# Cross-attention in the fused layer: where the memory tokens' RMS factor is applied, and the unit dependencies around it

A Trainium2 kernel in Tile, reviewed for correctness before it was run.

## The reference

~~~python
import math
import jax, jax.numpy as jnp
from jax import lax
import numpy as np
D_MODEL = 1024
BATCH = 1
SEQ = 256
DEPTH = 1
HEAD_DIM = 128
MOBA_HEADS = 6
MOBA_BLOCK = 256
MOBA_TOPK = 3
MOBA_QCHUNK = 32
GMLP_GROUPS = 6
GMLP_GROUP_DIM = 128
GMLP_CHUNK = 128
XATTN_HEADS = 4
MEM_LEN = 256
ROPE_THETA = 500000.0
ROT_DIM = HEAD_DIM // 4
EPS = 1e-6
A_WIDTH = MOBA_HEADS * HEAD_DIM
B_WIDTH = GMLP_GROUPS * GMLP_GROUP_DIM
C_WIDTH = XATTN_HEADS * HEAD_DIM
IN_SPLITS = (A_WIDTH, A_WIDTH, A_WIDTH, A_WIDTH, B_WIDTH, B_WIDTH, B_WIDTH, C_WIDTH, C_WIDTH, D_MODEL, D_MODEL, D_MODEL)
IN_WIDTH = 4 * A_WIDTH + 3 * B_WIDTH + 2 * C_WIDTH + 3 * D_MODEL
kernel_name = "hybrid_moba_gmlp_xattn_gated_layer"
def rms_norm(x, g):
    xf = x.astype(jnp.float32)
    y = xf * lax.rsqrt(jnp.mean(xf * xf, axis=-1, keepdims=True) + EPS)
    return (y * g.astype(jnp.float32)).astype(x.dtype)
def layer_norm(x, g):
    xf = x.astype(jnp.float32)
    mu = jnp.mean(xf, axis=-1, keepdims=True)
    var = jnp.mean(jnp.square(xf - mu), axis=-1, keepdims=True)
    return ((xf - mu) * lax.rsqrt(var + EPS) * g.astype(jnp.float32)).astype(x.dtype)
def split_cols(t, widths):
    offs, acc = [], 0
    for w in widths[:-1]:
        acc += w
        offs.append(acc)
    return jnp.split(t, offs, axis=-1)
def partial_rope(x, pos):
    half = ROT_DIM // 2
    inv_freq = ROPE_THETA ** (-jnp.arange(0, ROT_DIM, 2, dtype=jnp.float32) / ROT_DIM)
    ang = pos.astype(jnp.float32)[:, None] * inv_freq[None, :]
    cos = jnp.cos(ang)[None, :, None, :].astype(x.dtype)
    sin = jnp.sin(ang)[None, :, None, :].astype(x.dtype)
    x1, x2, rest = x[..., :half], x[..., half:ROT_DIM], x[..., ROT_DIM:]
    return jnp.concatenate([x1 * cos - x2 * sin, x2 * cos + x1 * sin, rest], axis=-1)
def moba_attention(q, k, v):
    B, S, H, dh = q.shape
    n_blocks = -(-S // MOBA_BLOCK)
    k_sel_n = min(MOBA_TOPK, n_blocks)
    pad = n_blocks * MOBA_BLOCK - S
    scale = HEAD_DIM ** -0.5
    qh = jnp.transpose(q, (0, 2, 1, 3))
    kh = jnp.pad(jnp.transpose(k, (0, 2, 1, 3)), ((0, 0), (0, 0), (0, pad), (0, 0)))
    vh = jnp.pad(jnp.transpose(v, (0, 2, 1, 3)), ((0, 0), (0, 0), (0, pad), (0, 0)))
    k_blk = kh.reshape(B, H, n_blocks, MOBA_BLOCK, dh)
    v_blk = vh.reshape(B, H, n_blocks, MOBA_BLOCK, dh)
    k_mean = jnp.mean(k_blk.astype(jnp.float32), axis=3)
    b_ix = jnp.arange(B)[:, None, None, None]
    h_ix = jnp.arange(H)[None, :, None, None]
    blk_ids = jnp.arange(n_blocks)
    def chunk_fn(c):
        start = c * MOBA_QCHUNK
        qc = lax.dynamic_slice_in_dim(qh, start, MOBA_QCHUNK, axis=2)
        pos_q = start + jnp.arange(MOBA_QCHUNK)
        own = start // MOBA_BLOCK
        bs = jnp.einsum('bhqd,bhnd->bhqn', qc.astype(jnp.float32), k_mean)
        bs = jnp.where((blk_ids < own)[None, None, None, :], bs, -jnp.inf)
        _, sel_idx = lax.top_k(bs, k_sel_n)
        sel_valid = sel_idx < own
        k_sel = k_blk[b_ix, h_ix, sel_idx]
        v_sel = v_blk[b_ix, h_ix, sel_idx]
        lg_sel = jnp.einsum('bhqd,bhqkpd->bhqkp', qc, k_sel).astype(jnp.float32) * scale
        lg_sel = jnp.where(sel_valid[..., None], lg_sel, -jnp.inf)
        lg_sel = lg_sel.reshape(B, H, MOBA_QCHUNK, k_sel_n * MOBA_BLOCK)
        k_own = lax.dynamic_index_in_dim(k_blk, own, axis=2, keepdims=False)
        v_own = lax.dynamic_index_in_dim(v_blk, own, axis=2, keepdims=False)
        key_pos = own * MOBA_BLOCK + jnp.arange(MOBA_BLOCK)
        causal = key_pos[None, :] <= pos_q[:, None]
        lg_own = jnp.einsum('bhqd,bhpd->bhqp', qc, k_own).astype(jnp.float32) * scale
        lg_own = jnp.where(causal[None, None], lg_own, -jnp.inf)
        p = jax.nn.softmax(jnp.concatenate([lg_sel, lg_own], axis=-1), axis=-1).astype(v.dtype)
        p_sel = p[..., :k_sel_n * MOBA_BLOCK].reshape(B, H, MOBA_QCHUNK, k_sel_n, MOBA_BLOCK)
        p_own = p[..., k_sel_n * MOBA_BLOCK:]
        return (jnp.einsum('bhqkp,bhqkpd->bhqd', p_sel, v_sel)
                + jnp.einsum('bhqp,bhpd->bhqd', p_own, v_own))
    out = lax.map(chunk_fn, jnp.arange(S // MOBA_QCHUNK))
    return jnp.transpose(out, (1, 0, 3, 2, 4)).reshape(B, S, H * dh)
def gmlp_spatial_gate(u, v, ln_g, w_spatial, b_spatial):
    B, S, _ = v.shape
    vn = layer_norm(v, ln_g).reshape(B, S // GMLP_CHUNK, GMLP_CHUNK, GMLP_GROUPS, GMLP_GROUP_DIM)
    w_causal = jnp.tril(w_spatial)
    mixed = jnp.einsum('gts,bnsgd->bntgd', w_causal, vn) + jnp.transpose(b_spatial)[None, None, :, :, None]
    return u * mixed.reshape(B, S, B_WIDTH)
def memory_cross_attention(q, mem_n, w_mem_kv):
    B, S, _ = q.shape
    M = mem_n.shape[1]
    mk, mv = jnp.split(mem_n @ w_mem_kv, 2, axis=-1)
    qh = q.reshape(B, S, XATTN_HEADS, HEAD_DIM)
    kh = mk.reshape(B, M, XATTN_HEADS, HEAD_DIM)
    vh = mv.reshape(B, M, XATTN_HEADS, HEAD_DIM)
    lg = jnp.einsum('bshd,bmhd->bhsm', qh, kh).astype(jnp.float32) * (HEAD_DIM ** -0.5)
    p = jax.nn.softmax(lg, axis=-1).astype(q.dtype)
    return jnp.einsum('bhsm,bmhd->bshd', p, vh).reshape(B, S, C_WIDTH)
def setup_inputs(seed: int = 0) -> dict:
    key = jax.random.key(seed)
    ks = jax.random.split(key, 16)
    f32 = jnp.float32
    def nrm(k, shape, fan_in):
        return jax.random.normal(k, shape, f32) * (fan_in ** -0.5)
    def gain(k, shape):
        return 1.0 + 0.1 * jax.random.normal(k, shape, f32)
    return {
        "x": jax.random.normal(ks[0], (BATCH, SEQ, D_MODEL), f32),
        "mem": jax.random.normal(ks[1], (BATCH, MEM_LEN, D_MODEL), f32),
        "norm_g": gain(ks[2], (DEPTH, D_MODEL)),
        "mem_norm_g": gain(ks[3], (DEPTH, D_MODEL)),
        "final_norm_g": gain(ks[4], (D_MODEL,)),
        "w_in": nrm(ks[5], (DEPTH, D_MODEL, IN_WIDTH), D_MODEL),
        "w_mem_kv": nrm(ks[6], (DEPTH, D_MODEL, 2 * C_WIDTH), D_MODEL),
        "gmlp_ln_g": gain(ks[7], (DEPTH, B_WIDTH)),
        "w_spatial": nrm(ks[8], (DEPTH, GMLP_GROUPS, GMLP_CHUNK, GMLP_CHUNK), GMLP_CHUNK),
        "b_spatial": gain(ks[9], (DEPTH, GMLP_GROUPS, GMLP_CHUNK)),
        "w_branch_a": nrm(ks[10], (DEPTH, A_WIDTH, D_MODEL), A_WIDTH),
        "w_branch_b": nrm(ks[11], (DEPTH, B_WIDTH, D_MODEL), B_WIDTH),
        "w_branch_c": nrm(ks[12], (DEPTH, C_WIDTH, D_MODEL), C_WIDTH),
        "w_out": nrm(ks[13], (DEPTH, D_MODEL, D_MODEL), D_MODEL),
    }
def reference(x, mem, norm_g, mem_norm_g, final_norm_g, w_in, w_mem_kv, gmlp_ln_g,
              w_spatial, b_spatial, w_branch_a, w_branch_b, w_branch_c, w_out):
    B, S, _ = x.shape
    pos = jnp.arange(S)
    for layer in range(DEPTH):
        h = rms_norm(x, norm_g[layer])
        (qa, ka, va, ga, ub, vb, gb, qc, gc, ma, mb, mc) = split_cols(h @ w_in[layer], IN_SPLITS)
        qa = partial_rope(qa.reshape(B, S, MOBA_HEADS, HEAD_DIM), pos)
        ka = partial_rope(ka.reshape(B, S, MOBA_HEADS, HEAD_DIM), pos)
        va = va.reshape(B, S, MOBA_HEADS, HEAD_DIM)
        out_a = moba_attention(qa, ka, va) * jax.nn.silu(ga)
        out_b = gmlp_spatial_gate(ub, vb, gmlp_ln_g[layer], w_spatial[layer], b_spatial[layer]) * jax.nn.silu(gb)
        mem_n = rms_norm(mem, mem_norm_g[layer])
        out_c = memory_cross_attention(qc, mem_n, w_mem_kv[layer]) * jax.nn.silu(gc)
        y = (jax.nn.sigmoid(ma) * (out_a @ w_branch_a[layer])
             + jax.nn.sigmoid(mb) * (out_b @ w_branch_b[layer])
             + jax.nn.sigmoid(mc) * (out_c @ w_branch_c[layer]))
        x = x + y @ w_out[layer]
    return rms_norm(x, final_norm_g)
_drawn_inputs = setup_inputs
def setup_inputs(seed=0):
    import zlib
    import numpy as np
    out = dict(_drawn_inputs(seed))
    spreads = {}
    factors = {'mem_norm_g': 8.0, 'gmlp_ln_g': 2.676, 'b_spatial': 4.25}
    for name, (base, spread) in spreads.items():
        noise = np.random.default_rng([zlib.crc32(name.encode()), seed]).standard_normal(out[name].shape)
        drawn = base * np.exp(spread * noise) if base else spread * noise
        out[name] = __import__('jax').numpy.asarray(drawn.astype(out[name].dtype))
    for name, factor in factors.items():
        out[name] = (out[name] * factor).astype(out[name].dtype)
    return out
~~~

## The kernel before

This version passed the check below.

Parts that the change does not touch are left out, as marked.

~~~python
from contextlib import ExitStack
import numpy as np
import concourse.bass as bass
import concourse.tile as tile
from concourse import mybir
from concourse._compat import with_exitstack
from concourse.masks import make_identity
F32 = mybir.dt.float32
F32R = mybir.dt.float32r
BF16 = mybir.dt.bfloat16
AF = mybir.ActivationFunctionType
OP = mybir.AluOpType
AX = mybir.AxisListType
PSUM = bass.MemoryType.PSUM
D = 1024
S = 256
KD = D // 128
HA, GB, HC = 6, 6, 4
AW, BW, CW = 768, 768, 512
EPS = 1e-6
SCALE = 128 ** -0.5
NEG = -3.0e38
CH = 1024
PIECE = 2 * CH
NG = 2 * KD
LATE, LATER = range(26, 27), 1
PAD = 16
PITCH = PIECE + PAD
SPAN = {"fea": 2.78, "st": 1.365}
AHEAD = 1.2
ORDER = (1, 2, 5, 3, 6, 7, 4)
FAST = 5
SEQUENCE = ("qc0 . qc1 qc2 qc3 . q0 k0 . q1 . . k1 q2 . k2 q3 k3 . . q4 k4 . . q5 k5 . . ga0 ga1 . ga2 ga3 . . "
# ... lines 34 to 47 left out
TOK = ("vvb",)
HALVES = [("v", 0), ("k", 0), ("k", 1), ("v", 1), ("v", 2), ("k", 2), ("v", 3), ("k", 3), ("v", 4), ("k", 4), ("v", 5),
          ("k", 5), ("k", 6), ("k", 7), ("v", 6), ("v", 7)]
PLAN = plan()
PE, DVE, ACT, POOL, QUEUE = range(5)
RATE = (1.0, .93, .93, 1.0, 1.0)
class Units:
    def __init__(self, start, ahead, margin):
        self.t, self.ahead, self.margin = [start] * 5, ahead, margin
        self.todo, self.end, self.pe, self.room = [], {}, {}, 0.0
    def add(self, name, e, us, fn, after=(), first=False, wait=0.0, due=10 ** 6):
        self.todo.insert(0 if first else len(self.todo), (name, e, us, fn, tuple(after), wait, due))
    def chain(self, name, *parts, after=(), due=10 ** 6, first=False):
        for i, (e, us, fn) in enumerate(parts):
            n = name if i == len(parts) - 1 else f"{name}.{i}"
# ... lines 63 to 84 left out
    def slot(self, i, pe):
        now, u = self.t[PE], True
        while u:
# ... lines 88 to 90 left out
            if u:
# ... lines 92 to 98 left out
                at = self.ready(after)
                self.end[name] = (at if e is None else self.run(e, us, at)) + wait
                fn()
@with_exitstack
def tile_hybrid_layer(ctx: ExitStack, tc: tile.TileContext, mw, xT, mem, x, fin_g, ln_g, w, ws, w_sp, b_sp, b_spt, rope, out):
    nc = tc.nc
    ctx.enter_context(tc.manual_schedule())
    const = ctx.enter_context(tc.tile_pool(name="const", bufs=1))
    act = ctx.enter_context(tc.tile_pool(name="act", bufs=1))
    wts = ctx.enter_context(tc.tile_pool(name="wts", bufs=1))
    work = ctx.enter_context(tc.tile_pool(name="work", bufs=2))
    psum = ctx.enter_context(tc.tile_pool(name="psum", bufs=1, space=PSUM))
    V = {}
    def slot_tile(name, shape, tag, dt=F32):
        V[name] = act.tile(shape, dt, name=name, tag=tag)
# ... lines 114 to 118 left out
    def bank():
        return psum.tile([128, 512], F32, name="aux", tag="aux", bufs=4)
    def acc_bank():
        return psum.tile([128, 512], F32, name="acc", tag="acc", bufs=4)
# ... lines 123 to 126 left out
    LOPAD = 64
    RAW, SPL, LEAD, JT = 3, 5, 4, 2
# ... lines 129 to 146 left out
    PLAIN = [c for c, k in enumerate(chunks) if k[0] != "st"]
    place = {c: divmod(m, 2) for m, c in enumerate(PLAIN)}
    def raw_alloc(j):
        raw[j] = wts.tile([128, PIECE], F32, name="raw", tag="raw", bufs=RAW)
# ... lines 151 to 160 left out
    def form_tile(i):
        if f"form{i}" not in V:
            V[f"form{i}"] = (wts if i == 0 else act).tile([128, PIECE], F32, name=f"form{i}", tag=("f0", "mr")[i])
# ... lines 164 to 173 left out
    FORMS = {1: (0, 0), 5: (0, 1), 6: (0, 3), 4: (0, 2), 2: (1, 2), 7: (1, 1), 3: (1, 3)}
    def buf(g, i):
        return FORMS[i][0] ^ (g % 2)
    HOW = {5: (form_add, 8.0), 7: (form_add, 8.0), 4: (form_add, 8.0), 6: (form_sum, 1.5)}
    def split_alloc(c):
        if "hi" not in V:
            for n, pad in (("hi", 0), ("lo", LOPAD)):
                if pad:
                    wts.tile([128, pad], F32, name=n + "pad", tag=n + "pad")
                V[n] = wts.tile([128, SPL, CH], F32R, name=n, tag=n)
# ... lines 184 to 202 left out
    XW = S + 512
    st = [act.tile([128, NG + 4 * XW], F32, name="st0", tag="p1"), act.tile([128, 4 * XW], F32, name="st1", tag="p2")]
    gain = st[0][:, 0:NG]
    gains = const.tile([128, NG], F32, name="gains")
# ... lines 207 to 270 left out
    ones = const.tile([128, 128], F32R, name="ones")
    eps = const.tile([128, 1], F32, name="eps")
    ident = const.tile([128, 128], F32, name="ident")
# ... lines 274 to 283 left out
    def join_pair(name, h):
        if h % 2 == 0:
            V["j" + name] = work.tile([128, 2, S], F32, name="jt", tag="jt", bufs=JT)
        return V["j" + name]
    rstd = const.tile([128, 2], F32, name="rstd")
    rstm = const.tile([128, 2], F32, name="rstm")
    ssx = const.tile([128, 2], F32, name="ssx")
    ssm = const.tile([128, 2], F32, name="ssm")
# ... lines 292 to 294 left out
    rts = const.tile([128, 4], F32, name="rts")
# ... lines 296 to 298 left out
    def rms_diag(r, name):
        bc["d" + name] = dg = work.tile([128, 2, 2, 128], F32R, name="dg", tag="jt", bufs=JT)
# ... lines 301 to 309 left out
    def rms_out(name):
        bc[name] = work.tile([128, S], F32, name="bc", tag="ssq", bufs=1)
        nc.scalar.activation(bc[name], bc["p" + name][:, 0:S], AF.Copy)
    def rms_all(name, r):
        return (DVE, 1.2, lambda: rms_diag(r, name)), (PE, 0.24, lambda: rms_bcast(name)), \
            (ACT, 0.4, lambda: rms_out(name))
# ... lines 316 to 346 left out
    U = Units(4.5, AHEAD, 1.8)
    now = [0]
    def mm3(p, s_hi, s_lo, m_hi, m_lo, first, last):
        nc.tensor.matmul(p, s_hi, m_hi, start=first, stop=False)
        nc.tensor.matmul(p, s_hi, m_lo, start=False, stop=False)
        nc.tensor.matmul(p, s_lo, m_hi, start=False, stop=last)
    def scaled_lo(dl, p, f, dh):
        nc.vector.scalar_tensor_tensor(dl, p, f, dh.bitcast(F32), op0=OP.mult, op1=OP.subtract)
    def sub_lo(dl, p, dh):
        nc.vector.tensor_tensor(dl, p, dh.bitcast(F32), OP.subtract)
    def later(name, e, us, fn, *args, after=(), due=10 ** 6):
        U.add(name, e, us, lambda: fn(*args), after=list(after) + [f"c{now[0]}"], first=True, due=due)
    sig = {}
    def mm_tok(c):
# ... lines 361 to 380 left out
    def mm_mvk(c):
        if c == 0:
            acc["mv", 0] = [bank(), bank()]
            acc["mk"] = [acc_bank() for _ in range(HC)]
        if c == 6:
            rms_bcast("x")
            U.end["xrms.1"] = U.t[PE]
            U.slot(6, False)
        for i, (what, k) in enumerate(chunks[c][1:]):
# ... lines 390 to 397 left out
            else:
                long = [(p, wh[:, hsl(h)], V["m"][:, k].rearrange("p a s -> p (a s)")) for h, p in enumerate(acc["mk"])]
                short = [(p[:, 0:S], wl[:, hsl(h)], mh[:, k, :]) for h, p in enumerate(acc["mk"])]
                for j, (p, wt, m) in enumerate(short + long if k == KD - 1 else long + short):
                    nc.tensor.matmul(p, wt, m, start=k == 0 and j < HC, stop=k == KD - 1 and j >= HC)
        if chunks[c][2] == ("k", KD - 1):
            for h in range(HC):
                join_half("mk", h, c, acc["mk"][h])
        if c == KD - 1:
            U.add("mve", ACT, 1.25, evict_mv, after=["mrow", f"c{c}"], first=True)
    def sums(i):
        n = V["xt"]
# ... lines 410 to 420 left out
    GATE = {2: 0, 3: 1, 4: 2}
    TOKENS = {1: ("n", 0, 0), 2: ("n", 4, 0), 3: ("s", 4, 0), 4: ("n", 4, 1), 5: ("s", 4, 1), 6: ("s", 0, 0),
# ... lines 423 to 429 left out
    def mm_st(c):
# ... lines 431 to 433 left out
        key = ("st", g, "a" if i in (1, 6, 7, 4) else "b")
        first = half == 0 and i in (1, 2, 5)
        if first:
            acc[key] = acc_bank() if g < 3 else bank()
        p = acc[key]
# ... lines 439 to 451 left out
        for a in range(2):
            k = 2 * half + a
            for j, (x, wt) in enumerate(((sh, hi), (sh, lo), (sl, hi))):
                nc.tensor.matmul(p, x[:, k0 + k, tsl(t)], wt[c][:, a * 512:(a + 1) * 512],
                                 start=first and a + j == 0, stop=half == 1 and a + j == 3, skip_group_check=True)
        if half == 0:
            return
# ... lines 459 to 476 left out
        elif g == 4 and i == 4:
            gate(1, [f"w11_{g}", f"p{g}4"], at_br[1, 7])
            pair("y", "n2", KD)
        elif gi is not None and i == 4:
            for o in range(2):
                gate(o, [f"w11_{g}", f"w12_{g}", f"w22_{g}", f"p{g}4"] + ([] if gi else [f"c{at_br[o, 0]}"]), at_br[o, 3 * gi + 2] - 1)
# ... lines 483 to 485 left out
    def evict_mv():
        cross_tile()
        for t in range(2):
            h = V["cx"][:, 2, 2 * t:2 * t + 2, :].rearrange("p a b -> p (a b)")
            nc.scalar.activation(h, acc["mv", 0][t], AF.Copy, scale=rstm[:, t:t + 1])
    def evict_v(c, o):
        slot_tile("va", [128, 2, AW], "v0")
# ... lines 493 to 498 left out
    def mm_fea(c):
# ... lines 500 to 506 left out
        for i, (o, wt, m) in enumerate(passes):
            nc.tensor.matmul(o, wt, m, start=i == 0, stop=i == len(passes) - 1, skip_group_check=True)
        join_half(name, h, c, p)
    def join_half(name, h, c, p):
        pa, pb = p[:, 0:S], p[:, S:2 * S]
        def join(dst):
            if name == "mk":
                U.chain(f"mk{h}", (ACT, 0.4, lambda: nc.scalar.activation(dst, pa, AF.Copy)),
                        (DVE, 0.42, lambda: nc.vector.tensor_tensor(dst, dst, pb, OP.add)), after=[f"c{c + (h > 0)}"],
                        due=(7, 9, 9, 10)[h])
                return
            nc.scalar.activation(dst, pa, AF.Copy)
            U.end[f"e{c}{h}"] = U.run(ACT, 0.4, U.end[f"c{c}"])
            later(f"{name}{h}", DVE, 0.42, lambda: nc.vector.tensor_tensor(dst, dst, pb, OP.add), after=[f"e{c}{h}"],
                  due=c + 1)
        if name in ("q", "k"):
            if name == "q" and h == 0:
                slot_tile("qk", [128, HA, 2, S], "p1")
            join(V["qk"][:, h, int(name == "k"), :])
        elif name in ("qc", "mk"):
            i = int(name == "mk")
            cross_tile()
            join(V["cx"][:, i, h, :])
            if h % 2:
                n, high, low = (("qc", "och", "sg0"), ("mk", "ocl", "sg1"))[i]
                hs = slice(h - 1, h + 1)
                u = V["cx"][:, i, hs, :]
                def hi_part():
                    if n + "h" not in V:
                        slot_tile(n + "h", [128, HC, S], high, F32R)
                        slot_tile(n + "l", [128, HC, S], low, F32R)
                    nc.scalar.activation(V[n + "h"][:, hs, :], u, AF.Copy)
                if i:
                    U.add(f"mkf{h}", DVE, 0.7, lambda: nc.vector.tensor_tensor(
                        u, u, bc["m"][:, None, :].to_broadcast([128, 2, S]), OP.mult),
                        after=[f"mk{h - 1}", f"mk{h}", "mrms"], first=True)
                U.chain(f"{name}l{h}", (ACT, 0.62, hi_part),
                        (DVE, 0.7, lambda: sub_lo(V[n + "l"][:, hs, :], u, V[n + "h"][:, hs, :])),
                        after=[f"mkf{h}"] if i else [f"qc{h - 1}", f"qc{h}", "mrow"], first=True,
                        due=10 ** 6 if i else c + 4)
        elif name == "ub":
            if h == 4:
                slot_tile("ub", [128, 2, S], "ub")
            join(V["ub"][:, h - 4, :])
        elif name in ("ga", "gc"):
            if h == 0:
                slot_tile(name, [128, HA if name == "ga" else HC, S], name)
            join(V[name][:, h, :])
        elif name == "gb":
            g = join_pair(name, h)
            join(g[:, h % 2, :])
            if h % 2:
                u = V["ub"]
                U.chain(f"gbs{h // 2}", (ACT, 0.62, lambda: nc.scalar.activation(g, g, AF.Silu)),
                        (DVE, 0.69, lambda: nc.vector.tensor_tensor(u, u, g, OP.mult)),
                        after=[f"gb{h - 1}", f"gb{h}", "exps"], due=c + 4)
    mask = const.tile([128, 256], F32, name="mask")
    def setup_consts():
        slot_tile("trig", [128, 2, S], "trig")
        nc.sync.dma_start(V["trig"], rope)
        for i in range(4):
            nc.gpsimd.memset(mask[:, 64 * i:64 * i + 64], 0.0)
        for i in range(2):
            m = mask[:, 128 + 64 * i:192 + 64 * i]
            nc.gpsimd.affine_select(out=m, in_=m, pattern=[[-1, 64]], base=-64 * i, channel_multiplier=1,
                                    compare_op=OP.is_ge, fill=NEG)
    def rows(a, n):
        return bass.AP(tensor=a.tensor, offset=a.offset, ap=[[0, 128], [1, n]])
    def load_lng():
# ... lines 576 to 592 left out
    for t in range(2):
        U.add(f"xsq{t}", ACT, 1.25, lambda t=t: row_squares(V["xk"][:, t, :], ssx[:, t:t + 1]), after=[f"load_x{t}"],
              due=2 + t)
    U.chain("xrow", *rms_rows(ssx, rstd, rts[:, 0:2]), after=["xsq0", "xsq1"], due=3)
    U.add("xdiag", DVE, 1.2, lambda: rms_diag(rstd, "x"), after=["xrow"], due=3)
    def norm_k(k):
        z = V["xt"][:, k, :]
        nc.vector.scalar_tensor_tensor(z, z, gains[:, k:k + 1], bc["px"][:, 0:S], op0=OP.mult, op1=OP.mult)
    def norm_hi(i):
        if i == 0:
# ... lines 603 to 609 left out
    for i in range(KD // 2):
        U.chain(f"nx{i}", (ACT, 0.62, lambda i=i: norm_hi(i)), (DVE, 0.7, lambda i=i: norm_lo(i)),
                after=[f"nm{2 * i}", f"nm{2 * i + 1}"] + ["s11"] * (i == 3), due=(6, 6, 8, 9)[i])
    U.chain("sum", *[(DVE, 0.69, lambda i=i: sums(i)) for i in range(4)], after=["nx3"], due=[12, 13, 14, 15])
    for i in range(2):
        U.chain(f"sx{i}", (ACT, 1.05, lambda i=i: sums_hi(i)), (DVE, 1.28, lambda i=i: sums_lo(i)), after=["sum"],
                due=18 - i)
    for t in range(2):
        U.add(f"msq{t}", ACT, 1.25, lambda t=t: row_squares(V[f"mm{t}"], ssm[:, t:t + 1]),
              after=["load_mem"])
    U.chain("mrow", *rms_rows(ssm, rstm, rts[:, 2:4]), after=["msq0", "msq1"])
    U.add("consts", POOL, 1.3, setup_consts, after=["sx0"], wait=6.0)
    U.add("gmlp", None, 0, load_lng, after=["lns"], wait=8.0)
    U.add("wsp", None, 0, load_wsp, after=["rout2"], wait=8.0)
    U.add("cut", POOL, 1.6, cut_wsp, after=["wsp"])
    U.add("bsb", None, 0, load_bsb, after=["lna0", "lna1"], wait=8.0)
    def load_fin():
        slot_tile("fing", [128, D], "ga")
        nc.sync.dma_start(V["fing"], rows(fin_g, D))
    def mid_tile():
        if "mid" not in V:
            slot_tile("mid", [128, HC, 512], "xr")
    def rope_move(r, back):
        mid_tile()
        rows = V["mid"][:, 0 if r == 1 else HC - 1, 0:S]
        for i in range(4):
            part, own = rows[32 * i:32 * i + 32, :], V["qk"][0:32, 2 * r + i // 2, i % 2, :]
            nc.sync.dma_start(*((own, part) if back else (part, own)))
    def rope_pair(r):
        x, sh = (V["mid"][:, 0 if r == 1 else HC - 1, i * S:i * S + S] for i in range(2))
        nc.vector.stream_shuffle(sh, x, [(i + 16) % 32 for i in range(32)])
        nc.vector.tensor_tensor(sh, sh, V["trig"][:, 1, :], OP.mult)
        nc.vector.tensor_tensor(x, x, V["trig"][:, 0, :], OP.mult)
        nc.vector.tensor_tensor(x, x, sh, OP.add)
    def transpose4(p, blocks):
        for j, src in enumerate(blocks):
            nc.tensor.transpose(p[:, hsl(j)], src, ident)
    ST = {}
    def softmax_max(mx):
        nm = work.tile([128, 2], F32, name="nm", tag="nm", bufs=4)
        nc.vector.tensor_scalar(nm, mx, -SCALE, None, op0=OP.mult)
        return nm
    def softmax_exp(kind, h):
        nm, srcs = ST[kind + "m", h]
        sm = work.tile([128, 2], F32, name="sm", tag="sm", bufs=4)
        p = ST.get((kind + "s", h, "p"))
        if p is None:
            p = work.tile([128, 512], F32, name="p", tag="p", bufs=3)
# ... lines 658 to 662 left out
    def softmax_sum(kind, h):
        ST[kind + "r", h] = work.tile([128, 2], F32, name="rc", tag="rc", bufs=3)
# ... lines 665 to 670 left out
    def a_scores(h):
        q = V["qk"][:, h]
        ST["as", h] = ps = bank()
        nc.tensor.matmul(ps[:, 0:128], q[:, 0, 0:128], q[:, 1, 0:128], start=True, stop=True)
        high, low = (parts()[:, 1, 768 * i + 384 * (h % 2):768 * i + 384 * (h % 2) + 384] for i in range(2))
        mm3(ps[:, 128:384], high[:, 0:128], low[:, 0:128], high[:, 128:384], low[:, 128:384], True, True)
    def a_max(h):
        ps = ST["as", h]
        ST["as", h, "p"] = sc = work.tile([128, 512], F32, name="p", tag="p", bufs=3)
        nm = work.tile([128, 2], F32, name="nm", tag="nm", bufs=4)
        for t, (a, b) in enumerate(((0, 128), (128, 384))):
            m = mask[:, 128:256] if t == 0 else mask
            nc.vector.tensor_tensor_reduce(sc[:, a:b], ps[:, a:b], m, -SCALE, -NEG, OP.add, OP.min,
                                           nm[:, t:t + 1])
        ST["am", h] = (nm, (sc[:, 0:128], sc[:, 128:384]))
    def a_pT(h):
        p = ST["a", h][0]
# ... lines 688 to 707 left out
    def a_pT_out(h, low):
        if low:
            ST["aTl", h] = work.tile([128, S], F32R, name="atl", tag="jt", bufs=JT)
            sub_lo(ST["aTl", h], ST["ap", h][:, 0:S], ST["aT", h])
            return
        ST["aT", h] = work.tile([128, S], F32R, name="ath", tag="pt", bufs=3)
        ST["aT1", h] = work.tile([128, 128], F32, name="at1", tag="pt1", bufs=2)
        nc.scalar.activation(ST["aT", h], ST["ap", h][:, 0:S], AF.Copy)
        nc.scalar.activation(ST["aT1", h], ST["ap", h][:, S:384], AF.Copy)
    def a_pv(h):
        ST["ao", h] = ps = bank()
        mm3(ps[:, 0:S], V["vah"][:, hsl(h)], V["val"][:, hsl(h)], ST["aT", h], ST["aTl", h], True, False)
        nc.tensor.matmul(ps[:, 128:256], V["va"][:, 1, hsl(h)], ST["aT1", h], start=False, stop=True)
    def a_out(h):
        nc.scalar.activation(V["qk"][:, h, 0, :], ST["ao", h][:, 0:S], AF.Copy)
    def back(stage, n):
        n -= 3 if stage == "p" else 2
        return [] if n < 0 else [f"c{stage}{n}" if n < HC else f"a{stage}{n - HC}"]
    b_col = const.tile([128, GB], F32, name="b_col")
    lst = const.tile([128, 2, 2], F32, name="lst")
    lrs = const.tile([128, 2], F32, name="lrs")
    lrt = const.tile([128, 2], F32, name="lrt")
    def ln_stats():
        for t in range(2):
            st = work.tile([128, 2, 6], F32, name="bst", tag="bst")
            for i in range(2):
                nc.vector.bn_stats(st[:, i, :], V["vb"][:, t, 384 * i:384 * (i + 1)])
            nc.vector.bn_aggr(lst[:, t, :], st)
    U.add("lns", DVE, 2.4, ln_stats, after=["vvb.0", "w12_0", "w22_0"])
    HEADS = [f"as{h}" for h in range(HA)] + [f"cs{h}" for h in range(HC)]
    U.chain("lnr", (ACT, 1.6, lambda: nc.scalar.activation(lrt, lst[:, :, 1], AF.Sqrt, bias=eps, scale=1.0)),
            (DVE, 0.2, lambda: nc.vector.reciprocal(lrs, lrt)), after=["lns"] + HEADS)
    U.add("sqrts", None, 0, lambda: None, after=["mrow"])
    U.chain("mrms", *rms_all("m", rstm), after=["mrow"])
    def ln_centre(t):
        vb = V["vb"][:, t, :]
        nc.vector.scalar_tensor_tensor(vb, vb, lst[:, t, 0:1], V["lng"], op0=OP.subtract, op1=OP.mult)
    def ln_scale(t):
        nc.scalar.activation(V["vb"][:, t, :], V["vb"][:, t, :], AF.Copy, scale=lrs[:, t:t + 1])
    def c_scores(h):
        ST["cs", h] = ps = bank()
        for t in range(2):
            mm3(ps[:, t * S:(t + 1) * S], V["qch"][:, h, tsl(t)], V["qcl"][:, h, tsl(t)], V["mkh"][:, h, :],
                V["mkl"][:, h, :], True, True)
    def c_max(h):
        ps = ST["cs", h]
        mx = work.tile([128, 2], F32, name="mx", tag="mx", bufs=3)
        nc.vector.tensor_reduce(mx, ps.rearrange("p (t k) -> p t k", t=2), axis=AX.X, op=OP.max)
        ST["cm", h] = (softmax_max(mx), (ps[:, 0:256], ps[:, 256:512]))
    def c_pT(h):
        p = ST["c", h][0]
        ST["cp", h] = bank()
        transpose4(ST["cp", h], [p[:, hsl(j)] for j in (0, 2, 1, 3)])
    def mv_split(m, low):
        if (m, low) == (0, False):
            V["mvh"] = [slot_tile(f"mvh{t}", [128, 512], g, F32R) for t, g in enumerate(("v1", "ub"))]
            slot_tile("mvl", [128, 2, 512], "gc", F32R)
        src = V["cx"][:, 2, 2 * m:2 * m + 2, :].rearrange("p a b -> p (a b)")
        if low:
            sub_lo(V["mvl"][:, m, :], src, V["mvh"][m])
        else:
            nc.scalar.activation(V["mvh"][m], src, AF.Copy)
    for m in range(2):
        U.chain(f"mvs{m}", (ACT, 0.62, lambda m=m: mv_split(m, False)), (DVE, 0.7, lambda m=m: mv_split(m, True)),
                after=["mve"] + ([f"mvs{m - 1}"] if m else []))
    def c_pT_out(h, low):
        if low:
            ST["cTl", h] = work.tile([128, 512], F32R, name="ptl", tag="jt", bufs=JT)
            sub_lo(ST["cTl", h], ST["cp", h], ST["cT", h])
        else:
            ST["cT", h] = work.tile([128, 512], F32R, name="pth", tag="pt", bufs=3)
            nc.scalar.activation(ST["cT", h], ST["cp", h], AF.Copy)
    def c_pv(h):
        p, low = ST["cT", h], ST["cTl", h]
        ST["co", h] = ps = bank()
        for m in range(2):
            ks = slice(m * S, (m + 1) * S)
            mm3(ps[:, 0:S], V["mvh"][m][:, hsl(h)], V["mvl"][:, m, hsl(h)], p[:, ks], low[:, ks], m == 0, m == 1)
    def c_out(h):
        if "oc" not in V:
            mid_tile()
            V["oc"] = V["mid"][:, 1:3, :].rearrange("p a (b s) -> p (a b) s", b=2)
        nc.scalar.activation(V["oc"][:, h, :], ST["co", h][:, 0:S], AF.Copy)
    for h in range(HC):
        U.chain(f"cs{h}", (PE, 0.72, lambda h=h: c_scores(h)), (DVE, 0.9, lambda h=h: c_max(h)),
                (ACT, 1.15, lambda h=h: softmax_exp("c", h)),
                after=[f"qcl{h | 1}", f"mkl{h | 1}", "sqrts"] + back("p", h))
        U.chain(f"cn{h}", (DVE, 0.2, lambda h=h: softmax_sum("c", h)), (ACT, 0.85, lambda h=h: softmax_norm("c", h)),
                after=[f"cs{h}"])
        U.chain(f"cp{h}", (PE, 0.44, lambda h=h: c_pT(h)), (ACT, 0.62, lambda h=h: c_pT_out(h, False)),
                (DVE, 0.7, lambda h=h: c_pT_out(h, True)), after=[f"cn{h}"] + back("v", h))
        U.chain(f"cv{h}", (PE, 0.74, lambda h=h: c_pv(h)), (ACT, 0.4, lambda h=h: c_out(h)), after=[f"cp{h}", "mvs1"])
    U.chain("vas", (ACT, 0.85, lambda: va_split(False)), (DVE, 0.95, lambda: va_split(True)), after=["w11_0", "mvs1", "mkl1", "mkl3", "qcl3"])
    for h in range(HA):
        if h % 2 == 0:
            r = h // 2
            U.add(f"rin{r}", QUEUE, 1.6, lambda r=r: rope_move(r, False), wait=8.5,
                  after=[f"{n}{i}" for i in (h, h + 1) for n in "qk"] + ["consts"] + ([f"rout{r - 2}"] if r > 1 else []))
            U.add(f"rp{r}", DVE, 1.65, lambda r=r: rope_pair(r), after=[f"rin{r}"])
            U.add(f"rout{r}", QUEUE, 1.6, lambda r=r: rope_move(r, True), after=[f"rp{r}"], wait=6.5)
            U.chain(f"qks{r}", (ACT, 0.85, lambda r=r: qk_split(r, False)), (DVE, 0.95, lambda r=r: qk_split(r, True)),
                    after=[f"rout{r}", "vas.0"] + [f"as{h - 1}.0"] * (r > 0))
        U.chain(f"as{h}", (PE, 0.59, lambda h=h: a_scores(h)), (DVE, 0.9, lambda h=h: a_max(h)),
                (ACT, 1.0, lambda h=h: softmax_exp("a", h)), after=[f"qks{h // 2}", "sqrts"] + back("p", HC + h))
        U.chain(f"an{h}", (DVE, 0.2, lambda h=h: softmax_sum("a", h)), (ACT, 0.75, lambda h=h: softmax_norm("a", h)),
                after=[f"as{h}"])
        U.chain(f"ap{h}", (PE, 0.33, lambda h=h: a_pT(h)), (ACT, 0.62, lambda h=h: a_pT_out(h, False)), (DVE, 0.42, lambda h=h: a_pT_out(h, True)),
                after=[f"an{h}"] + back("v", HC + h))
        U.chain(f"av{h}", (PE, 0.59, lambda h=h: a_pv(h)), (ACT, 0.4, lambda h=h: a_out(h)), after=[f"ap{h}", "w11_0", "p04", "vas"])
    U.add("exps", ACT, 1.4, lambda: nc.scalar.preload_act_table(AF.Silu), after=["lnr"])
    for name, n in (("gc", HC), ("ga", HA)):
        U.add(name + "s", ACT, n * 0.25, lambda name=name: nc.scalar.activation(V[name], V[name], AF.Silu),
              after=["exps"] + [f"{name}{i}" for i in range(n)])
    U.add("silu", ACT, 1.4, lambda: nc.scalar.preload_act_table(AF.Sigmoid), after=["gcs", "gas", "gts.0", "gbs2"])
    for t in range(2):
        U.chain(f"lna{t}", (DVE, 1.0, lambda t=t: ln_centre(t)), (ACT, 0.9, lambda t=t: ln_scale(t)), after=["lnr", "gmlp"],
                due=[at_br[0, 0] - 10 + t, at_br[0, 0] - 8 + t])
    def mix_unit(i):
        ST["mp", i] = p = bank()
        pv = p.rearrange("p (g t s) -> p g t s", g=2, t=2)
        for a in range(2):
            g = 2 * i + a
            for t in range(2):
                nc.tensor.matmul(pv[:, a, t, :], V["vb"][:, t, hsl(g)], V["wsp"][:, g, :],
                                 start=True, stop=True)
    def mix_tok(i):
        ST["mp", i] = p = bank()
        for a in range(2):
            g = 2 * i + a
            nc.tensor.matmul(p[:, a * S:a * S + S].rearrange("p (t s) -> p t s", t=2), V["wsp"][:, g, :],
                             V["vb"][:, :, hsl(g)], start=True, stop=True)
    def mix_gate(i, a):
        g = 2 * i + a
        pv, u = ST["mp", i][:, a * S:a * S + S].rearrange("p (t s) -> p t s", t=2), V["ut"][:, :, hsl(g)]
        nc.vector.scalar_tensor_tensor(u, pv, b_col[:, g:g + 1], u, op0=OP.add, op1=OP.mult)
    def turn_b(i):
        ST["bt", i] = p = bank()
        transpose4(p, [V["ut"][:, t, hsl(2 * i + a)] for a in range(2) for t in range(2)])
    def mix_bias(i):
        pv = ST["mp", i].rearrange("p (g t s) -> p g t s", g=2, t=2)
        ST["mix", i] = tmp = work.tile([128, 2, 2, 128], F32, name="mt2", tag="p", bufs=3)
        for a in range(2):
            b = V["bsb"][:, a, None, :].to_broadcast([128, 2, 128])
            nc.vector.tensor_tensor(tmp[:, a], pv[:, a], b, OP.add)
    def gate_unit(src, g):
        nc.vector.tensor_tensor(src, src, g, OP.mult)
    def two_split(name, views, after, due=10 ** 6):
        def hi_part():
            src, dh, _ = views()
            nc.scalar.activation(dh, src, AF.Copy)
        def lo_part():
            src, dh, dl = views()
            nc.vector.tensor_tensor(dl, src, dh.bitcast(F32), OP.subtract)
        U.chain(name, (ACT, 0.6, hi_part), (DVE, 0.68, lo_part), after=after, due=due)
    def alloc(*specs):
        def fn():
# ... lines 864 to 866 left out
    def alloc_a():
        slot_tile("ah", [128, HA, S], "ga", F32R)
        low = slot_tile("al0", [128, 4, S], "gc", F32R), slot_tile("al1", [128, 2, S], "v1", F32R)
        V["al"] = [low[0][:, 0:2, :], low[0][:, 2:4, :], low[1]]
    U.add("oaTa", None, 0, alloc_a, after=["ga_0", "ga_1", "ga_2", "gc_0", "gc_1", f"av{HA - 1}"])
    last_st = max(c for c in range(n_br) if chunks[c][0] == "st")
    for i in range(3):
        hs = slice(2 * i, 2 * i + 2)
        U.add(f"ga_{i}", DVE, 0.69, lambda hs=hs: gate_unit(V["qk"][:, hs, 0, :], V["ga"][:, hs, :]),
              after=[f"av{2 * i}", f"av{2 * i + 1}", "gas"], due=at_br[0, 0] - 6)
        two_split(f"oaT{i}", lambda i=i, hs=hs: (V["qk"][:, hs, 0, :], V["ah"][:, hs, :], V["al"][i]),
                  [f"ga_{i}", "oaTa"], due=at_br[0, 0] - 4 + i)
    U.add("ocTa", None, 0, alloc(("och", [128, HC, S], "och", F32R), ("ocl", [128, HC, S], "ocl", F32R)),
          after=[f"cs{h}" for h in range(HC)])
    U.chain("gts", (ACT, 1.1, lambda: nc.scalar.activation(V["gt"], V["gt"], AF.Silu)),
            (DVE, 1.25, lambda: nc.vector.tensor_tensor(V["ut"], V["ut"], V["gt"], OP.mult)),
            due=[at_br[0, 0] - 4, at_br[0, 0] - 3], after=["exps", "w11_1", "w12_1", "w22_1", "p14"])
    for i in range(2):
        U.chain(f"mix{i}", (PE, 0.87, lambda i=i: mix_tok(i)), (DVE, 0.42, lambda i=i: mix_gate(i, 0)),
                (DVE, 0.42, lambda i=i: mix_gate(i, 1)), due=[at_br[0, 3] - 7 + i, at_br[0, 3] - 5 + i, at_br[0, 3] - 5 + i], after=["lna0", "lna1", "cut", "gts"])
    U.chain("mix2", (PE, 0.87, lambda: mix_unit(2)), (DVE, 0.85, lambda: mix_bias(2)), after=["lna0", "lna1", "cut", "bsb"])
    U.add("mg2", DVE, 0.69, lambda: nc.vector.tensor_tensor(
        V["ub"].rearrange("p g s -> p (g s)"), V["ub"].rearrange("p g s -> p (g s)"),
        ST["mix", 2].rearrange("p g t s -> p (g t s)"), OP.mult),
        after=["mix2", "gbs2"], due=chunks.index(("fea", "gb", 5)) + 5)
    U.add("obTa", None, 0, alloc(("obh", [128, GB, S], "vb", F32R), ("obl", [128, GB, S], "v0", F32R)),
          after=["mix0", "mix1", "mix2"])
    for i in range(2):
        hs = slice(2 * i, 2 * i + 2)
        U.add(f"bt{i}", PE, 0.44, lambda i=i: turn_b(i), after=[f"mix{i}", "obTa"], due=at_br[0, 3] - 4 + i)
        two_split(f"obT{i}", lambda i=i, hs=hs: (ST["bt", i].rearrange("p (g s) -> p g s", g=2), V["obh"][:, hs, :],
                                                 V["obl"][:, hs, :]), [f"bt{i}"], due=at_br[0, 3] - 2 + i)
    two_split("obT2", lambda: (V["ub"], V["obh"][:, 4:6, :], V["obl"][:, 4:6, :]), ["mg2", "obTa"], due=at_br[0, 3])
    for i in range(2):
# ... lines 901 to 903 left out
        two_split(f"ocT{i}", lambda hs=hs: (V["oc"][:, hs, :], V["och"][:, hs, :], V["ocl"][:, hs, :]),
                  [f"gc_{i}", "ocTa", f"c{at_br[0, 0]}"], due=at_br[0, 6] - 2)
    U.add("fin", None, 0, load_fin, after=[f"c{n_br - 2}"], wait=8.0)
    BR = [("a", k) for k in range(HA)] + [("b", k) for k in range(GB)] + [("c", k) for k in range(HC)]
    def y_units(half, i, after):
        k = slice(4 * half + 2 * i, 4 * half + 2 * i + 2)
        def turn():
            ST["y", half, i] = bank()
            transpose4(ST["y", half, i], [sig[half][:, t, hsl(2 * i + a)] for a in range(2) for t in range(2)])
            split2(ST["y", half, i].rearrange("p (k s) -> p k s", k=2), V["yh"][:, k, :], V["yl"][:, k, :])
            U.run(DVE, 0.7, U.run(ACT, 0.62, U.t[PE]))
        U.add(f"yt{half}{i}", PE, 0.44, turn, after=after, due=n_br + 1 if half else at_br[1, 6])
    def mm_br(c):
        _, half, part = chunks[c]
        for i in range(2):
            br, k = BR[2 * part + i]
            n, gi = {"a": (HA, 0), "b": (GB, 2), "c": (HC, 4)}[br]
            sh, sl = (V["ah"], None) if br == "a" else (V[f"o{br}h"], V[f"o{br}l"])
            if k == 0:
                acc[br, half] = [acc_bank(), acc_bank()]
            for t in range(2):
                low = sl[:, k, tsl(t)] if sl is not None else V["al"][k // 2][:, k % 2, tsl(t)]
                mm3(acc[br, half][t], sh[:, k, tsl(t)], low, hi[c][:, i * 512:(i + 1) * 512],
                    lo[c][:, i * 512:(i + 1) * 512], k == 0, k == n - 1)
        if k == n - 1:
            for t in range(2):
                y, sg = (sig[g + half][:, t, :] for g in (0, gi))
                nc.vector.tensor_tensor(sg, acc[br, half][t], sg, OP.mult)
                if br != "a":
                    nc.vector.tensor_tensor(y, y, sg, OP.add)
# ... lines 934 to 937 left out
    ss = const.tile([128, 2, 4], F32, name="ss")
    fb = const.tile([128, 4], F32, name="fb")
    def residual_parts():
        V["identr"] = work.tile([128, 128], F32R, name="identr", tag="ssq", bufs=1)
        nc.scalar.activation(V["identr"], ident, AF.Copy)
        V["xks"] = [work.tile([128, 256], F32R, name="xks", tag="jt", bufs=JT) for _ in range(2)]
# ... lines 944 to 957 left out
    def out_part(col, t, a, b, i):
# ... lines 959 to 963 left out
        jk = work.tile([128, 512], F32, name="jk", tag="p", bufs=3)
        nc.scalar.activation(jk[:, 0:b - a], z, AF.Square, accum_out=ss[:, t, i:i + 1])
    def out_gain(t, a, b):
        z = V["xk"][:, t, a:b]
        nc.gpsimd.tensor_tensor(z, z, V["fing"][:, a:b], OP.mult)
    def out_bias(t, n):
        s = ss[:, t, 0:1]
        if n == 3:
            nc.vector.tensor_tensor(fb[:, 2:3], s, ss[:, t, 1:2], OP.add)
            s = fb[:, 2:3]
        nc.vector.tensor_scalar(fb[:, t:t + 1], s, 1.0 / D, EPS, op0=OP.mult, op1=OP.add)
    def out_store(t, n):
        rt = work.tile([128, 1], F32, name="rt1", tag="rt1")
        nc.scalar.activation(rt, ss[:, t, n - 1:n], AF.Sqrt, bias=fb[:, t:t + 1], scale=1.0 / D)
        rf = work.tile([128, 1], F32, name="rf", tag="rf")
        nc.vector.reciprocal(rf, rt)
        z = V["xk"][:, t, :]
        last = acc[1, 1, 256][:, 256:512] if t else z[:, 768:D]
        nc.vector.tensor_scalar(z[:, 0:256], z[:, 0:256], rf, None, op0=OP.mult)
        if t:
            nc.sync.dma_start(out[:, t, 0:256], z[:, 0:256])
        nc.scalar.activation(z[:, 256:512], z[:, 256:512], AF.Copy, scale=rf)
        nc.sync.dma_start(out[:, t, 256 if t else 0:512], z[:, 256 if t else 0:512])
        nc.vector.scalar_tensor_tensor(z[:, 768:D], last, rf, V["fing"][:, 768:D], op0=OP.mult, op1=OP.mult)
        nc.scalar.activation(z[:, 512:768], z[:, 512:768], AF.Copy, scale=rf)
        (nc.scalar if t else nc.sync).dma_start(out[:, t, 512:D], z[:, 512:D])
# ... lines 990 to 1076 left out
def kernel(x, mem, norm_g, mem_norm_g, final_norm_g, w_in, w_mem_kv, gmlp_ln_g, w_spatial, b_spatial,
# ... lines 1078 to 1125 left out
    rope = np.tile(np.stack([np.concatenate([cs, cs]), np.concatenate([-sn, sn])], axis=1), (4, 1, 1))
# ... lines 1127 to 1141 left out
    for nm, a in arrays.items():
        feed[f"in_{nm}_dram"] = a
        args.append(nc.dram_tensor(f"in_{nm}_dram", a.shape, mybir.dt.from_np(a.dtype), kind="ExternalInput").ap())
    args.append(nc.dram_tensor("out_0_dram", (128, 2, D), F32, kind="ExternalOutput").ap())
# ... lines 1146 to 1151 left out
~~~

## The change

The per-token RMS factor of the memory is no longer multiplied into the projected keys before their high/low split. The keys are split as they leave the join, and the factor, broadcast along the key axis in `bc["m"]`, is applied to the finished logits in `c_max`. One `tensor_tensor_reduce` per query tile scales the logits, leaves them in SBUF and yields the row maximum, and the exponential then works in place on that tile. This removes the two `mkf` passes from the path to the keys and lets the `mrms` broadcast run later.

~~~diff
--- before.py
+++ after.py
@@ -535,15 +535,11 @@
                     if n + "h" not in V:
                         slot_tile(n + "h", [128, HC, S], high, F32R)
                         slot_tile(n + "l", [128, HC, S], low, F32R)
                     nc.scalar.activation(V[n + "h"][:, hs, :], u, AF.Copy)
-                if i:
-                    U.add(f"mkf{h}", DVE, 0.7, lambda: nc.vector.tensor_tensor(
-                        u, u, bc["m"][:, None, :].to_broadcast([128, 2, S]), OP.mult),
-                        after=[f"mk{h - 1}", f"mk{h}", "mrms"], first=True)
                 U.chain(f"{name}l{h}", (ACT, 0.62, hi_part),
                         (DVE, 0.7, lambda: sub_lo(V[n + "l"][:, hs, :], u, V[n + "h"][:, hs, :])),
-                        after=[f"mkf{h}"] if i else [f"qc{h - 1}", f"qc{h}", "mrow"], first=True,
+                        after=[f"{name}{h - 1}", f"{name}{h}", "mrow"], first=True,
                         due=10 ** 6 if i else c + 4)
         elif name == "ub":
             if h == 4:
                 slot_tile("ub", [128, 2, S], "ub")
@@ -737,9 +733,9 @@
     HEADS = [f"as{h}" for h in range(HA)] + [f"cs{h}" for h in range(HC)]
     U.chain("lnr", (ACT, 1.6, lambda: nc.scalar.activation(lrt, lst[:, :, 1], AF.Sqrt, bias=eps, scale=1.0)),
             (DVE, 0.2, lambda: nc.vector.reciprocal(lrs, lrt)), after=["lns"] + HEADS)
     U.add("sqrts", None, 0, lambda: None, after=["mrow"])
-    U.chain("mrms", *rms_all("m", rstm), after=["mrow"])
+    U.chain("mrms", *rms_all("m", rstm), after=["mrow", "mkl1", "mkl3", "qcl3"])
     def ln_centre(t):
         vb = V["vb"][:, t, :]
         nc.vector.scalar_tensor_tensor(vb, vb, lst[:, t, 0:1], V["lng"], op0=OP.subtract, op1=OP.mult)
     def ln_scale(t):
@@ -750,11 +746,14 @@
             mm3(ps[:, t * S:(t + 1) * S], V["qch"][:, h, tsl(t)], V["qcl"][:, h, tsl(t)], V["mkh"][:, h, :],
                 V["mkl"][:, h, :], True, True)
     def c_max(h):
         ps = ST["cs", h]
+        ST["cs", h, "p"] = sc = work.tile([128, 512], F32, name="p", tag="p", bufs=3)
         mx = work.tile([128, 2], F32, name="mx", tag="mx", bufs=3)
-        nc.vector.tensor_reduce(mx, ps.rearrange("p (t k) -> p t k", t=2), axis=AX.X, op=OP.max)
-        ST["cm", h] = (softmax_max(mx), (ps[:, 0:256], ps[:, 256:512]))
+        for t in range(2):
+            a, b = t * S, t * S + S
+            nc.vector.tensor_tensor_reduce(sc[:, a:b], ps[:, a:b], bc["m"], 1.0, NEG, OP.mult, OP.max, mx[:, t:t + 1])
+        ST["cm", h] = (softmax_max(mx), (sc[:, 0:256], sc[:, 256:512]))
     def c_pT(h):
         p = ST["c", h][0]
         ST["cp", h] = bank()
         transpose4(ST["cp", h], [p[:, hsl(j)] for j in (0, 2, 1, 3)])
@@ -788,11 +787,11 @@
             mid_tile()
             V["oc"] = V["mid"][:, 1:3, :].rearrange("p a (b s) -> p (a b) s", b=2)
         nc.scalar.activation(V["oc"][:, h, :], ST["co", h][:, 0:S], AF.Copy)
     for h in range(HC):
-        U.chain(f"cs{h}", (PE, 0.72, lambda h=h: c_scores(h)), (DVE, 0.9, lambda h=h: c_max(h)),
+        U.chain(f"cs{h}", (PE, 0.72, lambda h=h: c_scores(h)), (DVE, 1.2, lambda h=h: c_max(h)),
                 (ACT, 1.15, lambda h=h: softmax_exp("c", h)),
-                after=[f"qcl{h | 1}", f"mkl{h | 1}", "sqrts"] + back("p", h))
+                after=[f"qcl{h | 1}", f"mkl{h | 1}", "sqrts", "mrms"] + back("p", h))
         U.chain(f"cn{h}", (DVE, 0.2, lambda h=h: softmax_sum("c", h)), (ACT, 0.85, lambda h=h: softmax_norm("c", h)),
                 after=[f"cs{h}"])
         U.chain(f"cp{h}", (PE, 0.44, lambda h=h: c_pT(h)), (ACT, 0.62, lambda h=h: c_pT_out(h, False)),
                 (DVE, 0.7, lambda h=h: c_pT_out(h, True)), after=[f"cn{h}"] + back("v", h))
~~~

## The check

The check is the build for the chip, then a run in the instruction-level simulator with its race detector on. The run must end, and the outputs must be finite and agree with the reference within bounds. The ways it can end:

A. it passes
B. a data race: two accesses to the same memory (SBUF, PSUM or DRAM) that nothing orders, a PSUM bank conflict among them
C. a semaphore race: a wait that different increments can meet, or an increment or clear that is not ordered with a wait and can change what the wait sees
D. deadlock or hang: instructions wait on each other for ever, whether the build finds the cycle, the simulator stops, or the run times out
E. NaN or inf turns up in an output or on the way
F. wrong values: finite, but they differ from the reference by more than the check allows
G. a read of memory that was never written or still holds another tile's data, or an access out of bounds
H. the build refuses the kernel: no space, an operand or instruction that the hardware rules do not allow, or a check of the builder such as low-precision accumulation
I. the chip stops the program with an error

## The review, before the run

**Algebra and layout.** The logit for query q and memory token m is q·k[m]. Scaling key m by its factor therefore equals scaling column m of the logits.
- The removed code multiplied `u` of shape [128, 2, S] by `bc["m"][:, None, :]`, so `bc["m"]` runs along the memory index in the order of `mkh` and `mkl`.
- `c_scores` uses those tiles as moving operand, so columns `t*S:(t+1)*S` of `ps` carry the same index, and each half meets the whole 256-wide `bc["m"]`.
- The values are scaled on their own by `rstm` in `evict_mv`. No visible code other than the split reads the finished key part of `cx`.

**The reduce.** The call copies the argument order of `a_max`: out, in0, in1, scale, initial value, op0, op1, accumulator.
- `a_max` gets a right masked minimum only if the scale applies after op0. Here the scale is 1.0, so that point is moot.
- Starting a maximum from `NEG` = -3e38 is sound.
- `mx` still holds the unscaled maximum, and `softmax_max` multiplies it by -SCALE as before.
- One input is in PSUM and one in SBUF, which keeps to the PSUM page's limit of one PSUM tensor input per VectorE instruction.
- All shapes are [128, 256].

**The exponential.** The key `("cs", h, "p")` is what `ST.get((kind + "s", h, "p"))` looks up, so `p` becomes `sc`.
- The sources are `sc[:, 0:256]` and `sc[:, 256:512]`, with the same widths as the old PSUM views. In-place use already exists for kind "a".
- The body of `softmax_exp` is partly hidden. `a_max` passes -SCALE, so the two kinds may need different exponent scales. If that choice followed the presence of `p` instead of `kind`, this change would give wrong values. Keeping 1.0, max and `softmax_max` fits a choice by `kind`. This place deserves the least trust.

**Tag "p", 3 slots.** Allocation moves from the exponential to `c_max`.
- `back("p", h)` gates the whole `cs` chain, so head 3 waits for `cp0`, a0 for `cp1` and a1 for `cp2`.
- The worst case is c2, c3 and a0, which is three. Each releasing transpose is emitted before the write that waits for it.

**Tag "ssq", 1 slot.** `bc["m"]` now lives until `c_max(3)`. The other visible tenant is `identr` in `residual_parts`, which belongs to the end of the layer. Squares that might use the tag precede `mrow`.

**Tag "jt", 2 slots.** `dg` is now written after the key and query splits.
- Only the gb 4/5 pair can hold a slot for long, since `ub` has two heads.
- The `atl` and `ptl` tiles come after `cs`, which now waits for `mrms`. One slot is left for `dg`, and it is freed by `rms_bcast`.

**PSUM banks.** `ps` is now released after `c_max` rather than after the exponential, so aux pressure falls. During the memory projection the mv pair and `px` take three of four aux banks, and `pm` does not join them.

**Unit graph.**
- `mkl` waits for `mk{h-1}`, `mk{h}` and `mrow`. `mrms` waits for `mrow`, `mkl1`, `mkl3` and `qcl3`. `cs` waits for `mrms`. There is no cycle.
- Names registered later are already used this way by `vas`.
- `mrow` stays on the `mkl` chain, which preserves the ordering the old path got through `mrms`.
- No visible unit refers to `mkf`. A hidden reference would stall the list.

**Ordering.** `bc["m"]` goes from ACT to DVE, `sc` from DVE to ACT and `ps` from PE to DVE. All are tracked tiles, so Tile supplies the waits, and no semaphore is hand-written.

**Numerics.** The memory rows are unit normal, so `rstm` is near 1 and the unnormalised keys split with the same relative error. The factor multiplies fp32 logits, with the same broadcast precision as before.

**Schedule drift.** DVE loses 2 × 0.7 us of `mkf` and gains 4 × 0.3 us in `c_max`. The due units before `mm_br` should hardly move.

Chances: A 82%, B 1%, C 1%, D 4%, E 1%, F 6%, G 2%, H 3%, I 0%.

Forecast: A

## The result

The version passed the check.

## An earlier try

An earlier version of this change deadlocked:

~~~text
DeadlockException: Deadlock detected!
Tile mkh_361 (needed by I-363, InstActivation from kernel.py::538) is waiting for a slot of tag 'ocl' of pool 'act' (bufs=1); all of that tag's slots are held by mm1_298.
Tile raw_431 (needed by I-432, InstDMACopy from kernel.py::153) is waiting for a slot of tag 'raw' (without tag= or offset=, a tile's tag is its name) of pool 'wts' (bufs=3); all of that tag's slots are held by raw_263, raw_294, raw_371.
If the tiles on a line above must be live at the same time, raise bufs= for their tag or give some of them another tag.
  line 1145, in kernel: with tile.TileContext(nc) as tc:
~~~

From that version to this one:

~~~diff
--- before.py
+++ after.py
@@ -532,19 +532,19 @@
                 hs = slice(h - 1, h + 1)
                 u = V["cx"][:, i, hs, :]
                 def hi_part():
                     if n + "h" not in V:
                         slot_tile(n + "h", [128, HC, S], high, F32R)
                         slot_tile(n + "l", [128, HC, S], low, F32R)
                     nc.scalar.activation(V[n + "h"][:, hs, :], u, AF.Copy)
                 U.chain(f"{name}l{h}", (ACT, 0.62, hi_part),
                         (DVE, 0.7, lambda: sub_lo(V[n + "l"][:, hs, :], u, V[n + "h"][:, hs, :])),
-                        after=[f"{name}{h - 1}", f"{name}{h}"] + ["mrow"] * (1 - i), first=True,
+                        after=[f"{name}{h - 1}", f"{name}{h}", "mrow"], first=True,
                         due=10 ** 6 if i else c + 4)
         elif name == "ub":
             if h == 4:
                 slot_tile("ub", [128, 2, S], "ub")
             join(V["ub"][:, h - 4, :])
         elif name in ("ga", "gc"):
             if h == 0:
                 slot_tile(name, [128, HA if name == "ga" else HC, S], name)
             join(V[name][:, h, :])
~~~

## Which parts matter

Each of these was run through the same check:

- the change without its part at lines 741 to 741 (from `U.chain("mrms", *rms_all("m", rstm), after=["mrow"])`) of the kernel before: passed the check
- the change without its part at lines 754 to 756 (from `mx = work.tile([128, 2], F32, name="mx", tag="mx", bufs=3)`) of the kernel before: gave wrong values ("output 0 (1, 256, 1024): relative error 1.187e-01 (under 2e-2 is asked for); farthest at (0, 95, 695): 0.20252060890197754 for -0.9321701526641846")

## Why

**The key split and the slot it takes over.** This is the place an earlier try broke. `slot_tile(n + "h", [128, HC, S], high, F32R)` puts `mkh` on tag `ocl`, a one-slot tag that `mm1` also uses.

In code order `mm1` comes first and holds the slot. The activation in `hi_part` comes next as the first write of `mkh`; it is the waiter. The only visible reader of `mm1` is the `msq1` unit, `row_squares(V[f"mm{t}"], ...)`, also an ACT unit.

With `["mrow"] * (1 - i)` the key chain had no tie to that reader. The unit list could place `hi_part` ahead of `msq1`. ACT would then wait for `ocl`, and the read that frees `ocl` would stand behind it on the same engine.

The message confirms the waiter (`kernel.py::538`), the tag and the holder. That `msq1` was the read still to come is inferred, since some lines are left out. The `raw` line of the message is probably the same stall reaching the weight loads; that is not settled.

In the lines shown, the old code had this order through `mkf`, then `mrms`, then `mrow`, then `msq0` and `msq1`. The passing version states it directly: `after=[f"{name}{h - 1}", f"{name}{h}", "mrow"]`.

**The factor on the logits.** With `mkf` gone, `c_max` is the one place where the memory RMS factor reaches the keys. `bc["m"]` runs along the 256 memory positions, which is the column order of each half of `ps`. Scaling column m equals scaling key m.

The run without the `c_max` part gave a relative error of 1.187e-01 against a bound of 2e-2, so the check does see this factor. The likely reason is that the inputs multiply `mem_norm_g` by 8.0, which enlarges the logits. A spread of a few percent in the factor then moves the softmax visibly.

**Maximum and exponential use the same scaled logits.** The reduce writes scaled logits to `sc` and its maximum to `mx`, and `ST["cm", h]` passes on views of `sc`. Leaving the views on `ps` would exponentiate unscaled logits (not run in that form). The body of `softmax_exp` is left out. The pass shows that it handles kind "c" correctly with `p` already set.

**Factor before use.** `cs{h}` now lists `"mrms"`, whose plain name belongs to the last link of the chain, `rms_out`. So `bc["m"]` exists when `c_max` is emitted, and tile tracking orders the ACT write before the DVE read. Without that name, `c_max` could look up a missing entry (not run).

**Slots of tag "p".** The tile is now taken in `c_max`, one link earlier than before. `back("p", h)` gates the whole chain: c3 waits for `cp0` and a0 for `cp1`. Among the score heads no fourth tile is asked for while three are live.

**The later `mrms`.** The added names `"mkl1", "mkl3", "qcl3"` are not needed for this check, since the run without them passed. Their purpose is presumably timing. No timing is shown.

Not settled: whether every hidden tenant of tag `ssq` stays clear of the longer life of `bc["m"]` by design or by the present unit order.

## On a chip

No chip run is shown, so the values and timing there are open. The new reduce takes one input from PSUM and one from SBUF, which keeps the rule in the Trainium skill's PSUM page against two PSUM tensor inputs on VectorE. The older `a_max` in the same code already uses the same instruction form.

## The review in hindsight

The forecast was right. The step that decided it was: "`mrow` stays on the `mkl` chain, which preserves the ordering the old path got through `mrms`." The earlier try, which differed from this version in that dependency alone, deadlocked.

The review left the reason out. It never said which buffer that ordering protects, although `high` for the keys is visibly `"ocl"`. It walked through tags "p", "ssq" and "jt" but not the tags of the split tiles. The message names `ocl` with `mm1` as holder, so this was the slot in the changed area that failed in the earlier try. That `mm1` sits on `ocl` is in lines left out, but a writer on a one-slot tag whose dependencies change was reason enough to ask who held it before.

The care spent on "jt" rested partly on `mrms` running late. The run without that part passed, so the late start was not needed for the pass.

"`rstm` is near 1" holds for the split error, but it says nothing about how much the factor matters. Leaving it off the logits misses the bound about sixfold. The doubt about `softmax_exp` was fairly named, and the pass closes it for these values.

## What to carry to other kernels

When a change takes a step out of a dependency chain, list everything that the step ordered by transit, slot reuse included. Here the removed multiply also kept a tile behind a read of the old holder of its one-slot tag, and the try that lost this order deadlocked. When a scale moves from an operand to a product, check that it is applied once, along the same axis, and before both the maximum and the exponential: the run without it gave wrong values even though the factor is close to one.
